# A change to a kernel

A Trainium2 kernel in raw Bass. Each change is traced through the code before it is run; then its result is given, and at the end why.

## The inputs

From the reference program:

~~~python
D_MODEL = 1024
BATCH = 1
SEQ = 512
DEPTH = 2
N_META = 16
N_EVEN = (DEPTH + 1) // 2
N_ODD = DEPTH // 2
LRU_WIDTH = D_MODEL // 2
LRU_HEADS = 4
LRU_HEAD_DIM = LRU_WIDTH // LRU_HEADS
CONV_WIDTH = 4
LRU_C = 8.0
MLA_HEADS = 8
MLA_NOPE = 64
MLA_ROPE = 32
MLA_V = 64
MLA_Q_RANK = D_MODEL // 4
MLA_KV_RANK = D_MODEL // 8
ATTN_BLOCK = 128
EVEN_IN = 2 * LRU_WIDTH + MLA_Q_RANK + MLA_KV_RANK + MLA_ROPE
EVEN_MIX = LRU_WIDTH + MLA_HEADS * MLA_V
RET_HEADS = 4
RET_QK_DIM = D_MODEL // RET_HEADS
RET_V_DIM = 2 * RET_QK_DIM
RET_CHUNK = 128
RET_IN = 2 * RET_HEADS * RET_QK_DIM + 2 * RET_HEADS * RET_V_DIM
RET_MIX = RET_HEADS * RET_V_DIM
D_FF = 4 * D_MODEL
ROPE_BASE = 10000.0
DN_ALPHA = (2 * DEPTH) ** 0.25
DN_BETA = (8 * DEPTH) ** -0.25
EPS = 1e-5
NEG_INF = -1e30
N_MIXERS = 2
N_CONV_LAYERS = (DEPTH + N_MIXERS - 1) // N_MIXERS
N_ATTN_LAYERS = DEPTH // N_MIXERS
CONV_WIDTH_2 = 3
N_HEADS = 16
KV_LATENT = 128
N_IDX_HEADS = 8
IDX_DIM = 64
TOPK_MAX = 256
def setup_inputs(seed=0):
    out = dict(first_inputs(seed))
    for name, value in second_inputs(seed + 1).items():
        if name != "x":
            out[name + "_2"] = value
    return out
def setup_inputs(seed=0):
    import zlib
    import numpy as np
    out = dict(_drawn_inputs(seed))
    spreads = {}
    factors = {'ev_b_rg_a': 8.0,
     'ev_b_rg_x': 8.0,
     'ev_q_norm_g': 8.0,
     'ev_kv_norm_g': 8.0,
     'kv_norm_g_2': 8.0,
     'kidx_ln_g_2': 8.0,
     'kidx_ln_b_2': 8.0,
     'router_bg_2': 8.0,
     'router_be_2': 7.974}
    for name, (base, spread) in spreads.items():
        noise = np.random.default_rng([zlib.crc32(name.encode()), seed]).standard_normal(out[name].shape)
        drawn = base * np.exp(spread * noise) if base else spread * noise
        out[name] = __import__('jax').numpy.asarray(drawn.astype(out[name].dtype))
    for name, factor in factors.items():
        out[name] = (out[name] * factor).astype(out[name].dtype)
    return out
~~~

## The kernel

This version passes the check below. Parts that the changes do not touch are left out, as marked.

~~~python
import math
from contextlib import ExitStack, nullcontext
import numpy as np
import concourse.bass as bass
from concourse import mybir
F = mybir.dt.float32
FR = mybir.dt.float32r
U = mybir.dt.uint32
I = mybir.dt.int32
ALU = mybir.AluOpType
ACT = mybir.ActivationFunctionType
AX = mybir.AxisListType.X
# ... lines 13 to 16 left out
SENT = -3.0e38
NSLOT = 5
# ... lines 19 to 21 left out
CAP = 64
NOV = 15
NB = 64 + NOV
NG = 4
BIG = 4096.0
# ... lines 27 to 29 left out
GROWS = ["ln1_g_2", "ln1_b_2", "ln2_g_2", "ln2_b_2"]
class Signal:
# ... lines 32 to 35 left out
    def mark(self, *keys, by=1):
        self.n += by
        for k in keys:
            self.at[k] = self.n
        return self.sem, by
    def land(self, *keys):
        return self.mark(*keys, by=16)
# ... lines 43 to 48 left out
        return key in self.at
class Rehearsal:
    def quiet(self, *a, **k):
# ... lines 52 to 58 stand in the diff
    def If(self, cond):
        return nullcontext()
class Engine:
# ... lines 62 to 66 left out
    def wait_ge(self, sem, n):
        if not self.real or self.seen.get(sem.name, 0) >= n:
            return
        assert n > 0, sem.name
        self.e.wait_ge(sem, n)
        self.seen[sem.name] = n
    def mm(self, o, l, r, start, stop):
        return self.e.matmul(o, l, r, start=start, stop=stop, skip_group_check=True)
# ... lines 75 to 82 left out
    def cp(self, o, i):
        return self.e.tensor_copy(o, i)
    def tt(self, o, a, b, op):
        return self.e.tensor_tensor(o, a, b, op)
    def ts(self, o, a, s1, s2, op0, op1=None):
        if op1 is None:
            return self.e.tensor_scalar(o, a, s1, None, op0)
        return self.e.tensor_scalar(o, a, s1, s2, op0, op1)
    def stt(self, o, a, s, b, op0, op1):
        return self.e.scalar_tensor_tensor(out=o, in0=a, scalar=s, in1=b, op0=op0, op1=op1)
# ... lines 93 to 96 left out
    def rsum(self, o, i):
        return self.e.reduce_sum(o, i, AX)
    def rmax(self, o, i):
        return self.e.reduce_max(o, i, AX)
    def scan(self, o, a, b):
        return self.e.tensor_tensor_scan(o, a, b, 0.0, ALU.mult, ALU.add)
    def dma(self, o, i):
        return self.e.dma_start(o, i)
# ... lines 105 to 111 left out
    def take(self, e, key):
        i = self.n % len(self.places)
        self.n += 1
        if self.holder[i] is not None:
            self.emptied(e, self.holder[i])
        self.holder[i] = key
        self.where[key] = self.places[i]
        return self.places[i]
    def drain(self, e):
        for i, key in enumerate(self.holder):
# ... lines 122 to 124 left out
def program(nc, A, out):
    ctx = ExitStack()
    with ctx:
# ... lines 128 to 131 left out
        ring = sb("ring", [128, NSLOT, 2048])
# ... lines 133 to 138 left out
        HX = place("hx", 8192, F, 0)
# ... lines 140 to 144 left out
        cst = sb("cst", [128, 1024])
        vrow = sb("vrow", [128, 128])
        VT = sb("VT", [128, 128])
        sm = sb("small", [128, 512])
        smu = sb("smallu", [128, 320], U)
        ps = ctx.enter_context(nc.psum_tensor("ps", [128, 4096], F))
        class Arena:
            def __init__(self, at=0):
                self.at = at
            def take(self, *dims):
                n = 1
                for d in dims:
                    n *= d
                v = AR[:, self.at:self.at + n]
                self.at += n
                assert self.at <= ARC, self.at
                if len(dims) == 2:
                    v = v.rearrange("p (a b) -> p a b", a=dims[0])
                if len(dims) == 3:
# ... lines 164 to 173 stand in the diff
            return ap.rearrange("p (a b) -> p a b", a=2)
        def split(u, T, p0=0, p1=128):
# ... lines 176 to 191 left out
        Xd = nc.dram_tensor("x_rows", (512, 1024), F, kind="Internal").ap()
        Yd = nc.dram_tensor("y_rows", (1024, 1024), F, kind="Internal").ap()
        Bd = nc.dram_tensor("bias_rows", (16, 640), F, kind="Internal").ap()
        const_in, vrow_in, x_in, rope_in, gate_in, grow_in = (
            signal(n + "_in") for n in ("const", "vrow", "x", "rope", "gate", "grow"))
        rot_in, decay_in, gb_in, bias_in, norm_in, rows_out, lut_in, lut_out, out_done = (
            signal(n) for n in ("rot_in", "decay_in", "gb_in", "bias_in", "norm_in", "rows_out", "lut_in", "lut_out",
                               "out_done"))
        slot_in = [signal(f"slot{i}_in") for i in range(NSLOT)]
        more_in = [signal(f"more{i}_in") for i in range(7)]
# ... lines 202 to 206 left out
        summed, turned, gated, normed, scored, weighed, ranked, upped, downed = (
            signal("pe_" + n) for n in
            ("summed", "turned", "gated", "normed", "scored", "weighed", "ranked", "upped", "downed"))
        act_emptied, dve_emptied = signal("act_emptied"), signal("dve_emptied")
        w_hi, w_lo, x_hi, x_lo, x_lo_pool = (signal(n) for n in ("w_hi", "w_lo", "x_hi", "x_lo", "x_lo_pool"))
        dve_init, dve_lru, dve_ln, dve_soft, dve_rot, dve_ret, dve_rows, dve_dsa, dve_route, dve_moe = (
            signal("dve_" + n) for n in
            ("init", "lru", "ln", "soft", "rot", "ret", "rows", "dsa", "route", "moe"))
        act_lru, act_ln, act_soft, act_ret, act_rows, act_dsa, act_moe = (
            signal("act_" + n) for n in ("lru", "ln", "soft", "ret", "rows", "dsa", "moe"))
        pool_lru, pool_ln, pool_rot, pool_rows, pool_moe = (
            signal("pool_" + n) for n in ("lru", "ln", "rot", "rows", "moe"))
        ov_pe, ov_act, ov_dve, ov_pool = ([signal(f"ov_{n}{l}") for l in range(2)] for n in ("pe", "act", "dve", "pool"))
# ... lines 220 to 226 left out
        U_ = {}
# ... lines 228 to 236 left out
        LOADS = []
# ... lines 238 to 275 left out
        FIRST = [len(LOADS)]
# ... lines 277 to 283 left out
        def load(e, n):
            srcs, _ = LOADS[n]
# ... lines 286 to 325 left out
        def dense(e, stage, cols, K, rhs, T, units, pair=True):
# ... lines 327 to 336 left out
            def by_lower(p, k, kn, kg, u, key):
                _, xl, _, ev = rhs(kg + k)
# ... lines 339 to 382 left out
        rb, onehot, lut = ar.take(16)[0:32], ar.take(2, 320)[0:32], ar.take(2, 320)[0:16]
        def start_sp(e):
            e.dma(cst[:, 0:768], A["c_mats"]).then_inc(*const_in.land())
            e.dma(cst[:, 768:1024], A["c_onesn"]).then_inc(*const_in.land("all"))
            X = A["x"][0]
# ... lines 388 to 411 left out
        def start_act(e):
            e.wait_ge(*dve_init["vrow"])
            r = 0
            for name, n in VROWS:
                a = A[name]
                a = a if len(a.shape) == 2 else a[0]
                if name == "ev_conv_w" or name == "conv_k_2":
                    src = a.rearrange("w (r c) -> (w r) c", c=128)
                else:
                    src = a.rearrange("l (r c) -> (l r) c", c=128)
# ... lines 422 to 435 left out
        def start_dve(e):
# ... lines 437 to 441 left out
            for f in range(8):
# ... lines 443 to 445 left out
                if f % 2 == 0:
                    e.wait_ge(*turned["x", f])
                    e.cp(hT[:, f, :], U_["x", f][:, 0:T1]).then_inc(*dve_emptied.mark(("x", f)))
                e.wait_ge(*x_hi["x", f])
                e.tt(HS[:, 1, f, :], hT[:, f, :], HS[:, 0, f, :].bitcast(F), ALU.subtract).then_inc(*x_lo.mark(("x", f)))
            e.wait_ge(*turned["vt"])
            e.cp(VT[:, :], U_["vt"][:, 0:128]).then_inc(*dve_emptied.mark("vt"))
            e.wait_ge(*summed["lut"])
            e.cp(lut, halves(U_["lut"][0:16, :])[:, :, 0:320]).then_inc(*dve_emptied.mark("lut"))
            e.wait_ge(*dve_emptied["vt"])
        def start_pool(e):
            e.wait_ge(*dve_init["eps"])
            e.wait_ge(*const_in["all"])
# ... lines 459 to 465 stand in the diff
        pR = ar.take(4, T1 + 3)
# ... lines 467 to 971 left out
        def half_x(l, hf):
            T = span(2 * l)[1]
            return lambda k: (BR[:, 0, k, 0:T], BR[:, 1, k, 0:T], x_hi["ff", l, hf, k], x_lo["ff", l, hf, k])
        def mlp_pe(e, units, l):
            for hf in range(2):
                T = span(2 * l)[1]
# ... lines 978 to 980 left out
        def mlp_act(e, l):
            T = span(2 * l)[1]
# ... lines 983 to 1000 left out
        def mlp_dve(e, l):
            T = span(2 * l)[1]
# ... lines 1003 to 1252 left out
        X = ar.take(4, 1024)
# ... lines 1254 to 1260 stand in the diff
            return bass.AP(a.tensor, off, [[0, parts], [1, n]])
        def backwards(a):
            (p, _), (_, n) = a.ap
            return bass.AP(a.tensor, a.offset + n - 1, [[p, 128], [-1, n]])
        def grid(a, *dims):
            return bass.AP(a.tensor, a.offset, [a.ap[0]] + [list(d) for d in dims])
        def rows_x(l):
            if l == 0:
                return lambda k: (HS[:, 0, k, 16:T1], HS[:, 1, k, 16:T1], x_hi["ln", 3, k], x_lo_pool["ln", 3, k])
            return lambda k: (HS[:, 0, k, 16:T1], HS[:, 1, k, 16:T1], x_hi["rows", k], x_lo["rows", k])
# ... lines 1271 to 1342 left out
        def centred(key, t):
            return act_rows["centred", key, t] if t % 2 else dve_rows["centred", key, t]
# ... lines 1345 to 1353 left out
        def factors(key, f):
            l, kind = key
# ... lines 1356 to 1368 left out
        def turn_dve(e, key, parts):
            for f in range(0, 8, 2):
                g, b = factors(key, f)
                e.wait_ge(*turned["x", key, 3, f])
                e.ts(xT(f), turn_bank(key, f), g, b, ALU.mult, ALU.add).then_inc(
                    *dve_emptied.mark(("bank", key, f // 2), ("xT", key, f)))
            if parts:
                for f in range(8):
                    e.wait_ge(*x_hi["rows", f])
                    e.tt(HS[:, 1, f, 16:T1], xT(f), HS[:, 0, f, 16:T1].bitcast(F), ALU.subtract).then_inc(
# ... lines 1379 to 1394 stand in the diff
                e.wait_ge(*ev)
            e.dma(GB[:, 0, :], spread(A[GROWS[2 * kind]], 1024 * l, 1024)).then_inc(*gb_in.land())
            e.dma(GB[:, 1, :], spread(A[GROWS[2 * kind + 1]], 1024 * l, 1024)).then_inc(*gb_in.land(key))
# ... lines 1398 to 1405 left out
        def finish_dve(e, l):
            for t in range(4):
                bn(e, t, 1)
                mean_dve(e, t, (l, 0))
# ... lines 1410 to 1417 stand in the diff
            bb = bias_row()
            e.wait_ge(*turned["turn", l, 6])
            e.dma(bb[:, 0:8], spread(A["router_bg_2"], 8 * l, 8)).then_inc(*bias_in.land())
            e.dma(bb[:, 8:72], spread(A["router_be_2"], 64 * l, 64)).then_inc(*bias_in.land(l))
            if l == 0:
                load_gb(e, (0, 0), summed[("proj", 0), 7])
            else:
                load_gb(e, (1, 0), pool_rows["x", 1, 3])
# ... lines 1426 to 1461 left out
        def conv_dve(e):
            for m in CMS:
# ... lines 1464 to 1466 left out
                if m >= 16:
# ... lines 1468 to 1477 left out
                    for j in (1, 2):
                        e.wait_ge(*dve_rows.now)
                        e.stt(v, ub[:, i, j:j + 512], vec("conv_k_2", 8 * j + f), v, ALU.mult, ALU.add).then_inc(
                            *dve_rows.mark(("conv", f)))
                if m < 8:
                    e.wait_ge(*summed["conv", m])
                    e.wait_ge(*dve_rows["conv", m])
                    e.tt(v, v, U_["conv", m][:, 0:512], ALU.mult).then_inc(*dve_emptied.mark(("conv", m)))
                    e.wait_ge(*x_hi["conv", m])
                    e.tt(YS[:, 1, m, 0:512], v, YS[:, 0, m, 0:512].bitcast(F), ALU.subtract).then_inc(
# ... lines 1488 to 1495 stand in the diff
            proj_dve(e, 0, 8)
            finish_dve(e, 0)
# ... lines 1498 to 1504 stand in the diff
        madd = ar.take(4, 512)
# ... lines 1506 to 1533 left out
        def tok_out(key, t, n):
            return U_[key, t // 2][:, 512 * (t % 2):512 * (t % 2) + n]
# ... lines 1536 to 1663 left out
        def dsa_dve(e):
# ... lines 1665 to 1696 left out
            for i in range(1, 4):
# ... lines 1698 to 1712 left out
                src = sc
                e.wait_ge(*dve_dsa["sc", i])
                for r in range(16):
# ... lines 1716 to 1719 left out
                    src = wk
# ... lines 1721 to 1752 left out
            for k in range(16):
                e.wait_ge(*x_hi["dsa", k])
                H_ = (HS, YS)[k // 8]
                e.tt(H_[:, 1, k % 8, 0:512], oT[k], H_[:, 0, k % 8, 0:512].bitcast(F), ALU.subtract).then_inc(
                    *x_lo.mark(("dsa", k)))
            proj_dve(e, 1, 16)
            finish_dve(e, 1)
        def dsa_pool(e):
            for h in range(16):
                i = h % 4
                src = bass.AP(Bd.tensor, 640 * h, [[1, 128], [1, 512]])
                e.wait_ge(*lut_out["all"])
                e.wait_ge(*dve_rows["y1", (0, 1), 3])
# ... lines 1766 to 1772 stand in the diff
            e.dma(G3[:, 128:192], spread(A["kidx_ln_g_2"], 0, 64)).then_inc(*norm_in.land())
            e.dma(G3[:, 192:256], spread(A["kidx_ln_b_2"], 0, 64)).then_inc(*norm_in.land("g"))
        ar.at = base
        xg = ar.take(NG, 512)
        xgT = ar.take(2, 4, 128)
        hs = ar.take(2, 256)
        hhT = ar.take(2, 2, CAP)
        yy = ar.take(3, 512)
        ovw = ar.take(3, 2048)
        ar.at = base
        yl = ar.take(6, 1024)
        YL = [(yl[:, 2 * t, :], yl[:, 2 * t + 1, :]) for t in range(3)] + [(HX[:, 0:1024], HX[:, 1024:2048])]
        flat = tmpA[:, :, :].rearrange("p a b -> p (a b)")
        at = [0]
        def tk(n):
            v = flat[:, at[0]:at[0] + n]
            at[0] += n
            assert at[0] <= 6 * T1
# ... lines 1791 to 1807 stand in the diff
        Yh = Yd.rearrange("a (b n) -> (a b) n", b=2)
        EW = [(A["exp_w1_2"][l], A["exp_w3_2"][l], A["exp_w2_2"][l]) for l in range(2)]
        def gate_of(l):
            return sm[:, 200 + 8 * l:208 + 8 * l]
        def over_of(l):
            return smu[:, 240 + 16 * l:256 + 16 * l].bitcast(I)
# ... lines 1814 to 1823 left out
            seq += [(0, e_), (1, e_), (2, e_ - 1)]
# ... lines 1825 to 1837 stand in the diff
        def moe_load(e, l, n):
            c, x = seq[n]
# ... lines 1840 to 1857 stand in the diff
                moe_load(e, l, n)
# ... lines 1859 to 1874 stand in the diff
            for o in range(4):
                q = e.tp(u[:, 128 * o:128 * o + 128], v[:, o, :], ident)
            return q
        def up_mm(e, units, key, xs, w1, w3):
            u = units.take(e, key)
            ends = []
            for k in range(8):
                for c, w in enumerate((w1, w3)):
                    q = e.mm(u[CAP * c:CAP * c + CAP, 512 * c:512 * c + 256],
                             xs[:, k % 4, CAP * (k // 4):CAP * (k // 4) + CAP], w[:, k, :], k == 0, k == 7)
# ... lines 1885 to 1903 left out
        def moe_pe(e, units, l):
            route_pe(e, units, l)
            for x in range(-1, 65):
# ... lines 1907 to 1911 left out
                if n < 64:
                    e.wait_ge(*xg_in[n % NG][l, n])
                    turn_rows(e, units, ("xgT", l, n), xg[:, n % NG, :]).then_inc(*turned.mark(("xgT", l, n)))
                if 0 <= x < 64:
# ... lines 1916 to 1920 left out
                    e.wait_ge(*dve_emptied["xgT", l, x])
# ... lines 1922 to 1927 stand in the diff
                    e.wait_ge(*wsignal(l, n)["moe", l, n])
# ... lines 1929 to 1934 left out
        def moe_act(e, l):
            e.wait_ge(*dve_route["x8", l])
            e.act(x8, x8, ACT.Exp).then_inc(*act_moe.mark(("x8", l)))
            e.wait_ge(*dve_route["t4", l])
            e.act(x4, t4, ACT.Exp).then_inc(*act_moe.mark(("x4", l)))
            for x in range(-1, 65):
                if x >= 1:
# ... lines 1942 to 1945 left out
                    e.acp(hhT[:, d % 2], halves(U_["hT", l, d][:, 0:2 * CAP])).then_inc(*act_emptied.mark(("hT", l, d)))
                if 0 <= x < 64:
                    e.wait_ge(*upped["w1", l, x])
                    if x >= 2:
# ... lines 1950 to 1958 stand in the diff
                    d = x - 1
                    e.wait_ge(*downed["left", l, d])
                    if d >= 3:
# ... lines 1962 to 2028 stand in the diff
                e.stt(ext, cnt, float(CAP * i), ext, ALU.is_gt, ALU.add).then_inc(*step.mark())
            e.wait_ge(*step.now)
# ... lines 2031 to 2086 stand in the diff
            e.tt(t4, t4, gs, ALU.mult).then_inc(*step.mark())
            e.wait_ge(*step.now)
            e.recip(wt[:, 0:4], t4).then_inc(*step.mark())
            e.wait_ge(*step.now)
            e.tt(wt[:, 4:8], wt[:, 0:4], x4, ALU.mult).then_inc(*step.mark(("gate", l)))
        def over_step(e, l, j):
            step = dve_moe
            if j < NOV:
                e.ts(jk, ovb, float(j), None, ALU.is_le).then_inc(*step.mark())
                e.wait_ge(*step.now)
                e.stt(jk, inc, float(j), jk, ALU.is_gt, ALU.mult).then_inc(*step.mark())
                e.wait_ge(*step.now)
                e.e.tensor_tensor_reduce(jk, jk, iota[:, 0:64], 1.0, 0.0, ALU.mult, ALU.add, oe[:, j:j + 1]).then_inc(
                    *step.mark())
                e.wait_ge(*step.now)
            elif j == NOV:
# ... lines 2103 to 2109 stand in the diff
                if n < 64:
# ... lines 2111 to 2126 stand in the diff
                    if d >= 3:
                        e.wait_ge(*yy_out[d % 3][l, d - 3])
                    e.cp(yy[CAP:2 * CAP, d % 3, :], U_["y", l, d][CAP:2 * CAP, 512:1024]).then_inc(
                        *dve_emptied.mark(("y", l, d)))
            over_run(e, l, over_dve)
            e.mset(sm[:, 242:243], 0.0).then_inc(*dve_moe.mark(("end", l)))
        def gather(e, dst, b):
            return e.e.indirect_dma_start(dst, None, Xh, bass.IndirectOffsetOnAxis(ap=ig[:, b:b + 1], axis=0),
                                          bounds_check=1023, oob_is_err=False)
# ... lines 2136 to 2145 stand in the diff
            e.wait_ge(*dve_route["ig", l])
# ... lines 2147 to 2153 stand in the diff
                    e.wait_ge(*turned["xgT", l, n])
                    gather(e, xg[:, n % NG, :], n + NG).then_inc(*xg_in[n % NG].land((l, n + NG)))
                if x >= 1:
                    d = x - 1
# ... lines 2158 to 2163 stand in the diff
            e.wait_ge(*dve_moe["over", l])
            n = e.e.value_load(over_of(l)[0:1, 15:16], min_val=0, max_val=NOV)
# ... lines 2166 to 2207 left out
        def over_act(e, l, j):
            e.wait_ge(*ov_pe[l]["w1", j])
            e.act(hs[CAP:2 * CAP, 0, :], U_["oup", l, j][0:CAP, 0:256], ACT.Silu).then_inc(*ov_act[l].mark(("silu", j)))
            e.wait_ge(*ov_pe[l]["hT", j])
            e.acp(hhT[:, 0], halves(U_["ohT", l, j][:, 0:2 * CAP])).then_inc(*ov_act[l].mark(("hT", j)))
            e.wait_ge(*ov_pe[l]["left", j])
            e.acp(yy[0:CAP, 0, :], U_["oy", l, j][0:CAP, 0:512]).then_inc(*ov_act[l].mark(("y", j)))
# ... lines 2215 to 2222 stand in the diff
            e.tt(d, d, U_["oup", l, j][CAP:2 * CAP, 512:768], ALU.mult).then_inc(*ov_dve[l].mark(("h", j)))
            e.wait_ge(*ov_pe[l]["right", j])
            e.cp(yy[CAP:2 * CAP, 0, :], U_["oy", l, j][CAP:2 * CAP, 512:1024]).then_inc(*ov_dve[l].mark(("y", j)))
            e.wait_ge(*ov_pool[l]["end", j])
        def over_pool(e, l, j):
            gather(e, xg[:, 0, :], 64 + j).then_inc(*ovx_in[l].land(j))
            e.wait_ge(*ov_act[l]["y", j])
            e.wait_ge(*ov_dve[l]["y", j])
            scatter(e, yy[:, 0, :], 64 + j).then_inc(*ovy_out[l].land(j))
# ... lines 2232 to 2369 left out
        def _(e):
            tensor(Engine(e, True))
        @block.scalar
        def _(e):
            scalar(Engine(e, True))
        @block.vector
        def _(e):
            vector(Engine(e, True))
        @block.gpsimd
        def _(e):
            pool(Engine(e, True))
        @block.sync
        def _(e):
            sync(Engine(e, True))
def constants():
    f = np.float32
    i = np.arange(128)
    mats = np.zeros((128, 768), f)
    mats[:, 0:128] = np.eye(128)
    mats[:, 128:256] = 1.0
    mats[:, 256:384] = np.where(i[None, :] > i[:, None], NEG, 0.0)
    mats[:, 384:512] = (i[:, None] < i[None, :])
    mats[:, 512:640] = i[None, :]
    for k in range(16):
        mats[80 + k, 640 + 64 + k] = -1.0
# ... lines 2395 to 2402 stand in the diff
    def angles(half):
        inv = np.power(f(10000.0), (-np.arange(half, dtype=f) / f(half)).astype(f)).astype(f)
# ... lines 2405 to 2412 left out
    lg = np.log(f(1.0) - np.power(f(2.0), (f(-5.0) - np.arange(4, dtype=f)))).astype(f)
# ... lines 2414 to 2419 left out
    onehot = (bucket[None, :] == np.arange(32)[:, None]).astype(f)
# ... lines 2421 to 2444 left out
~~~

## The check

Each version is built for the chip and then run in the instruction-level simulator with its race detector on. The run must end, and the outputs must be finite and agree with the reference within bounds. A version can fail by a data race, a semaphore race, a deadlock, NaN or inf, wrong values, a read of memory that it has not written, or a refusal by the build. The simulator fills memory that was never written with NaN and refuses most reads of bytes that still belong to an earlier tile.

## Change 1, to the kernel above

~~~diff
--- before.py
+++ after.py
@@ -52,7 +52,7 @@
         return self
     then_inc = wait_ge = matmul = transpose = activation = copy = tensor_copy = tensor_tensor = quiet
     tensor_scalar = scalar_tensor_tensor = reciprocal = memset = reduce_sum = reduce_max = dma_start = quiet
-    tensor_tensor_scan = tensor_tensor_reduce = bn_stats = bn_aggr = max = match_replace = quiet
+    tensor_tensor_scan = tensor_tensor_reduce = bn_stats = bn_aggr = max = max_index = match_replace = quiet
     indirect_dma_start = quiet
     def value_load(self, *a, **k):
         return 1
@@ -164,10 +164,9 @@
                     v = v.rearrange("p (a b c) -> p a b c", a=dims[0], b=dims[1])
                 return v
         ident, ones, tri, lstr, iota = (cst[:, i * 128:(i + 1) * 128] for i in range(5))
-        half = cst[:, 744:745]
-        slot_of = cst[:, 896:1024]
+        slot_of = cst[:, 896:960]
         rmat = cst[:, 640:736]
-        aid = cst[:, 736:744]
+        aid, empty = cst[:, 736:744], cst[:, 744:745]
         onesn = cst[:, 768:896]
         eps5, eps6 = sm[:, 0:1], sm[:, 1:2]
         def halves(ap):
@@ -459,7 +458,11 @@
             e.wait_ge(*dve_emptied["vt"])
             for i, name in enumerate(GROWS):
                 e.dma(vrow[16 * i:16 * i + 16, :], A[name].rearrange("l (r c) -> (l r) c", c=128)).then_inc(
-                    *grow_in.land("all"))
+                    *grow_in.land())
+            for l in range(2):
+                for i, name in enumerate(GROWS[0:2]):
+                    e.dma(sm[:, 384 + 16 * l + 8 * i:392 + 16 * l + 8 * i].rearrange("p (h o) -> p h o", h=2),
+                          A[name][l].rearrange("(h p o) -> p h o", h=2, o=4)).then_inc(*grow_in.land("all"))
             e.wait_ge(*dve_emptied["lut"])
             e.dma(Bd.rearrange("h (a b) -> h a b", a=2), lut).then_inc(*lut_out.land("all"))
         ar = Arena()
@@ -1254,7 +1257,7 @@
         GB = ar.take(2, 1024)
         base = ar.at
         VT2 = sm[:, 320:384]
-        r64, r8 = sm[:, 384:448], sm[:, 448:456]
+        GX = sm[:, 384:416].rearrange("p (l c) -> p l c", l=2)
         def xT(k):
             return hT[:, k, 16:T1]
         def spread(a, off, n, parts=128):
@@ -1379,16 +1382,14 @@
                         *x_lo.mark(("rows", f)))
         def turn_pool(e, key):
             e.wait_ge(*gb_in[key])
-            if key == (0, 1):
-                e.wait_ge(*x_lo["rows", 7])
+            e.wait_ge(*x_lo["rows", 7])
             for t in range(4):
                 x = X[:, t, :]
                 e.wait_ge(*turned["x", key, t, 7])
                 e.wait_ge(*centred(key, t))
                 e.tt(x, x, GB[:, 0, :], ALU.mult).then_inc(*pool_rows.mark())
                 e.wait_ge(*pool_rows.now)
-                e.tt(x, x, GB[:, 1, :], ALU.add).then_inc(*pool_rows.mark(("x",) + (KEYN[key],) + (t,)))
-        KEYN = {(0, 0): 0, (0, 1): 1, (1, 0): 2}
+                e.tt(x, x, GB[:, 1, :], ALU.add).then_inc(*pool_rows.mark(("x", 1, t)))
         def load_gb(e, key, *free):
             l, kind = key
             for ev in free:
@@ -1410,8 +1411,6 @@
             for t in range(4):
                 centre_dve(e, t, (l, 0))
             turn_dve(e, (l, 0), False)
-        def finish_pool(e, l):
-            turn_pool(e, (l, 0))
         def bias_row():
             return tmpA[:, 0, 288:360]
         def finish_sp(e, l):
@@ -1488,8 +1487,6 @@
                         *x_lo.mark(("conv", m)))
             e.wait_ge(*turned["vt2"])
             e.cp(VT2, U_["vt2"][:, 0:64]).then_inc(*dve_emptied.mark("vt2"))
-            e.ts(r64, iota[:, 0:64], -1.0, 64.0, ALU.mult, ALU.add).then_inc(*dve_rows.mark())
-            e.ts(r8, iota[:, 0:8], -1.0, 8.0, ALU.mult, ALU.add).then_inc(*dve_rows.mark())
             for t in range(4):
                 e.wait_ge(*turned["rows", t, 0])
                 e.cp(X[:, t, 0:512], U_["rows", t, 0][:, 0:512]).then_inc(*dve_emptied.mark(("rows", t, 0)))
@@ -1498,7 +1495,6 @@
         def conv_pool(e):
             e.wait_ge(*summed[("w2", 1, 1), 7])
             e.mset(ub[:, :, 0:2], 0.0).then_inc(*pool_rows.mark("pad"))
-            finish_pool(e, 0)
         ar.at = base - 2048
         oB = ar.take(8, 512)
         oT = [hT[:, k, 0:512] for k in range(8)] + [oB[:, k, :] for k in range(8)]
@@ -1766,7 +1762,6 @@
                 if h >= 4:
                     e.wait_ge(*dve_emptied["ds", 4 * (h - 4) + 3])
                 e.dma(TB[:, i, :], src).then_inc(*tb_in[i].land(h))
-            finish_pool(e, 1)
         def dsa_sp(e):
             e.wait_ge(*dve_rows["y1", (0, 1), 3])
             e.dma(G3[:, 0:128], spread(A["kv_norm_g_2"], 0, 128)).then_inc(*norm_in.land())
@@ -1791,17 +1786,15 @@
             return v
         lg = tk(4 * 72).rearrange("p (a b) -> p a b", a=4)
         bb = tk(72)
-        em, big, E_ = tk(256), tk(512), tk(512)
+        em, E_, EA, big = tk(256), tk(512), tk(512), tk(512)
         Es = tk(256).rearrange("p (a b) -> p a b", a=4)
-        cum = tk(320).rearrange("p (a b) -> p a b", a=5)
-        ext, inc, ovb, jk = tk(64), tk(64), tk(64), tk(64)
-        Pk, Bk = big[:, 0:256].rearrange("p (a b) -> p a b", a=2), em[:, 0:2 * NB].rearrange("p (a b) -> p a b", a=2)
-        g8, oh, x8 = tk(32), tk(32), tk(32)
-        m1, m2, gv, ev_, gs, t4, x4 = (tk(4) for _ in range(7))
-        eif, pos, ovk, qv = (tk(8) for _ in range(4))
-        bl = tk(8)
-        idv, idw, idx_ = tk(NB), tk(NB), tk(NB)
-        oe = tk(16)
+        cnt, ext, inc, ovb, jk = tk(64), tk(64), tk(64), tk(64), tk(64)
+        m8g, m8e, pen, x8 = (tk(32) for _ in range(4))
+        gf, t4, x4, gs = (tk(4) for _ in range(4))
+        ef, pos, ovk, qv, bl, oe = tk(8), tk(8), tk(8), tk(8), tk(8), tk(16)
+        idw = tk(64)
+        Bk = em[:, 0:128].rearrange("p (a b) -> p a b", a=8)
+        gix, eix = smu[:, 0:32], smu[:, 272:304]
         ig = smu[:, 32:32 + NB]
         isc = smu[:, 128:128 + NB]
         Xh = Xd.rearrange("a (b n) -> (a b) n", b=2)
@@ -1825,13 +1818,15 @@
         seq.append((2, 63))
         for n, what in enumerate(seq):
             ORDER[what] = n
+        def ring_slot(l, i):
+            return (FIRST[l] + (4 if i == 11 else i)) % NSLOT
         def wplace(l, n):
             i = n % 12
-            return ring[:, (FIRST[l] + i) % NSLOT] if i < NSLOT else (
-                HX[:, 2048 * (i - 5):2048 * (i - 4)] if i < 9 else ovw[:, i - 9, :])
+            return HX[:, 2048 * (i - 4):2048 * (i - 3)] if 4 <= i < 8 else (
+                ovw[:, i - 8, :] if 8 <= i < 11 else ring[:, ring_slot(l, i)])
         def wsignal(l, n):
             i = n % 12
-            return slot_in[(FIRST[l] + i) % NSLOT] if i < NSLOT else more_in[i - 5]
+            return more_in[i - 4] if 4 <= i < 11 else slot_in[ring_slot(l, i)]
         def wused(l, n):
             c, x = seq[n]
             return downed[l, x] if c == 2 else upped[l, x]
@@ -1840,18 +1835,18 @@
             W, v = EW[l][c][x], wplace(l, n)
             if n >= 12:
                 e.wait_ge(*wused(l, n - 12))
-            elif n < NSLOT:
-                kind, key = LOADS[FIRST[l] - NSLOT + n][1]
+            elif 4 <= n < 11:
+                e.wait_ge(*summed[("proj", l), 7])
+            else:
+                kind, key = LOADS[FIRST[l] - NSLOT + min(n, 4)][1]
                 e.wait_ge(*(w_lo[key] if kind == "lo" else summed[key]))
-            else:
-                e.wait_ge(*summed[("proj", l), 7])
             if c == 2:
                 src, dst = W.rearrange("(p o) n -> p o n", o=2), v.rearrange("p (o n) -> p o n", o=2)
             else:
                 src, dst = W.rearrange("(h p o) n -> p h (o n)", h=2, o=4), v.rearrange("p (h n) -> p h n", h=2)
             e.dma(dst, src).then_inc(*wsignal(l, n).land(("moe", l, n)))
         for i in range(NSLOT):
-            n = max(k for k in range(192) if k % 12 == i)
+            n = max(k for k in range(192) if k % 12 == (11 if i == 4 else i))
             before_load[FIRST[0] + i] = lambda n=n: [wused(0, n)]
         def moe_sp(e, l):
             for n in range(192):
@@ -1859,16 +1854,21 @@
         def route_pe(e, units, l):
             tok_pe(e, units, ("r", (l, 0)), 72, ("router", l))
             u = units.take(e, ("cum", l))
-            e.wait_ge(*dve_route["es", l])
-            for t in range(5):
-                o = u[:, 64 * t:64 * t + 64]
-                for i in range(min(t + 1, 4)):
-                    q = e.mm(o, lstr if i == t else ones, Es[:, i, :], i == 0, i == min(t, 3))
+            for i in range(4):
+                e.wait_ge(*dve_route["es", l, i])
+                e.mm(u[:, 64 * i:64 * i + 64], lstr, Es[:, i, :], i == 0, i == 3)
+                q = e.mm(u[:, 64 * i + 64:320].rearrange("p (a b) -> p a b", a=4 - i), ones,
+                         grid(Es[:, i, :], (0, 4 - i), (1, 64)), False, i == 3)
             q.then_inc(*ranked.mark(("cum", l)))
             u = units.take(e, ("idx", l))
+            e.wait_ge(*dve_route["onehot", l])
+            q = index_mm(e, u, 64, EA.rearrange("p (a b) -> p a b", a=8))
+            q.then_inc(*ranked.mark(("idx", l)))
+        def index_mm(e, u, n, rows):
             for c in range(8):
-                e.wait_ge(*dve_route["onehot", l, c])
-                e.mm(u[:, 0:NB], Pk[:, c % 2, :], Bk[:, c % 2, :], c == 0, c == 7).then_inc(*ranked.mark(("idx", l, c)))
+                for p in (0, CAP):
+                    q = e.mm(u[p:p + CAP, 0:n], big[:, 64 * c:64 * c + 64], rows[:, c, :], c == 0, c == 7)
+            return q
         def turn_rows(e, units, key, src):
             v = src.rearrange("s (p o) -> s o p", o=4)
             u = units.take(e, key)
@@ -1922,6 +1922,10 @@
                     a, b = up_mm(e, units, ("up", l, x), xgT[:, x % 2], *w)
                     a.then_inc(*upped.mark(("w1", l, x)))
                     b.then_inc(*upped.mark((l, x)))
+                if x == 3:
+                    u = units.take(e, ("more idx", l))
+                    e.wait_ge(*dve_route["more onehot", l])
+                    index_mm(e, u, 16, Bk).then_inc(*ranked.mark(("more idx", l)))
                 if x >= 1:
                     d = x - 1
                     n = ORDER[2, d]
@@ -1950,9 +1954,8 @@
                         e.wait_ge(*turned["hT", l, x - 2])
                     e.act(hs[CAP:2 * CAP, x % 2, :], U_["up", l, x][0:CAP, 0:256], ACT.Silu).then_inc(
                         *act_emptied.mark(("up", l, x)))
-                if x == 2:
+                if x == 16:
                     for t in range(4):
-                        e.wait_ge(*rows_out[l])
                         e.wait_ge(*pool_rows["x", 2 * l, 3])
                         e.act(X[:, t, :], X[:, t, :], ACT.Identity, scale=ALPHA).then_inc(*act_moe.mark(("alpha", l)))
                 if x >= 1:
@@ -1962,67 +1965,67 @@
                         e.wait_ge(*yy_out[d % 3][l, d - 3])
                     e.acp(yy[0:CAP, d % 3, :], U_["y", l, d][0:CAP, 0:512]).then_inc(*act_emptied.mark(("y", l, d)))
             over_run(e, l, over_act)
+        def rows_of(e, u, a, b, key):
+            e.ts(idw[:, 0:b - a], u, -1024.0, -1024.0, ALU.is_ge, ALU.mult).then_inc(*dve_route.mark())
+            e.wait_ge(*dve_route.now)
+            e.stt(ig[:, a:b], u, empty, idw[:, 0:b - a], ALU.add, ALU.add).then_inc(*dve_route.mark(key))
+            return e.ts(isc[:, a:b], u, empty, None, ALU.add)
         def route_dve(e, l):
+            step = dve_route
+            key = ("r", (l, 0))
+            i8, i64 = iota[:, 0:8], iota[:, 0:64]
+            def eight(v, t):
+                return v[:, 8 * t:8 * t + 8]
+            e.wait_ge(*bias_in[l])
+            for t in range(4):
+                G, et = lg[:, t, 0:8], em[:, 64 * t:64 * t + 64]
+                e.wait_ge(*summed[key, t])
+                e.tt(lg[:, t, :], tok_out(key, t, 72), bb, ALU.add).then_inc(*dve_emptied.mark((key, t // 2)))
+                e.wait_ge(*dve_emptied.now)
+                e.e.max(eight(m8g, t), G).then_inc(*step.mark())
+                e.wait_ge(*step.now)
+                e.e.max_index(eight(gix, t), eight(m8g, t), G).then_inc(*step.mark())
+                e.wait_ge(*step.now)
+                e.cp(gf[:, t:t + 1], gix[:, 8 * t:8 * t + 1]).then_inc(*step.mark())
+                e.wait_ge(*step.now)
+                e.ts(eight(pen, t), i8, gf[:, t:t + 1], SENT, ALU.not_equal, ALU.mult).then_inc(*step.mark())
+                e.wait_ge(*step.now)
+                e.tt(grid(et, (8, 8), (1, 8)), grid(lg[:, t, 8:72], (8, 8), (1, 8)), grid(eight(pen, t), (1, 8), (0, 8)),
+                     ALU.add).then_inc(*step.mark())
+                e.wait_ge(*step.now)
+                e.e.max(eight(m8e, t), et).then_inc(*step.mark())
+                e.wait_ge(*step.now)
+                e.e.max_index(eight(eix, t), eight(m8e, t), et).then_inc(*step.mark())
+                e.wait_ge(*step.now)
+                e.cp(ef[:, 2 * t:2 * t + 2], eix[:, 8 * t:8 * t + 2]).then_inc(*step.mark())
+                e.wait_ge(*step.now)
+                first = E_[:, 64 * t:64 * t + 64]
+                e.ts(first, i64, ef[:, 2 * t:2 * t + 1], None, ALU.is_equal).then_inc(*step.mark())
+                e.wait_ge(*step.now)
+                e.stt(Es[:, t, :], i64, ef[:, 2 * t + 1:2 * t + 2], first, ALU.is_equal, ALU.add).then_inc(
+                    *step.mark(("es", l, t)))
+            e.wait_ge(*step.now)
+            c64 = [(64, 8), (1, 64)]
+            e.tt(E_[:, 256:512], Es.rearrange("p a b -> p (a b)"), E_[:, 0:256], ALU.subtract).then_inc(*step.mark())
+            e.wait_ge(*step.now)
+            e.tt(grid(EA, *c64), grid(E_, *c64), grid(aid, (1, 8), (0, 64)), ALU.mult).then_inc(*step.mark())
+            e.wait_ge(*ranked["cum", l])
+            e.tt(grid(big, (256, 2), (1, 256)), grid(E_, (256, 2), (1, 256)), grid(U_["cum", l], (0, 2), (1, 256)),
+                 ALU.mult).then_inc(*step.mark())
+            e.wait_ge(*step.now)
+            e.rsum(pos, grid(big, *c64)).then_inc(*step.mark())
+            e.wait_ge(*step.now)
+            e.tt(grid(big, *c64), grid(slot_of, (0, 8), (1, 64)), grid(pos, (1, 8), (0, 64)), ALU.is_equal).then_inc(
+                *step.mark(("onehot", l)))
+            e.cp(cnt, U_["cum", l][:, 256:320]).then_inc(*dve_emptied.mark(("cum", l)))
+            e.tt(grid(x8, (8, 4), (1, 8)), lg[:, :, 0:8], grid(m8g, (8, 4), (0, 8)), ALU.subtract).then_inc(
+                *step.mark(("x8", l)))
+            e.tt(t4, grid(m8e[:, 1:2], (8, 4)), grid(m8e, (8, 4)), ALU.subtract).then_inc(*step.mark(("t4", l)))
+            e.wait_ge(*ranked["idx", l])
+            rows_of(e, U_["idx", l][:, 0:64], 0, 64, ("ig", l)).then_inc(*dve_emptied.mark(("idx", l)))
+        def more_index_dve(e, l):
             wt = gate_of(l)
             step = dve_route
-            def v48(a):
-                return grid(a, (8, 4), (1, 8))
-            def v464(a):
-                return grid(a, (64, 4), (1, 64))
-            def v864(a):
-                return grid(a, (64, 8), (1, 64))
-            def each(a, n):
-                return grid(a, (1, 4), (0, n))
-            r8b, r64b = grid(r8, (0, 4), (1, 8)), grid(r64, (0, 4), (1, 64))
-            G = lg[:, :, 0:8]
-            key = ("r", (l, 0))
-            for t in range(4):
-                e.wait_ge(*summed[key, t])
-                e.wait_ge(*bias_in[l])
-                e.tt(lg[:, t, :], tok_out(key, t, 72), bb, ALU.add).then_inc(*dve_emptied.mark((key, t // 2)))
-            e.wait_ge(*dve_emptied.now)
-            e.rmax(m1, G).then_inc(*step.mark())
-            e.wait_ge(*step.now)
-            e.tt(v48(x8), G, each(m1, 8), ALU.subtract).then_inc(*step.mark(("x8", l)))
-            e.tt(v48(g8), G, each(m1, 8), ALU.is_equal).then_inc(*step.mark())
-            e.wait_ge(*step.now)
-            e.tt(v48(g8), v48(g8), r8b, ALU.mult).then_inc(*step.mark())
-            e.wait_ge(*step.now)
-            e.rmax(gv, v48(g8)).then_inc(*step.mark())
-            e.wait_ge(*step.now)
-            e.tt(v48(oh), r8b, each(gv, 8), ALU.is_equal).then_inc(*step.mark())
-            e.wait_ge(*step.now)
-            e.ts(g8, oh, -SENT, SENT, ALU.mult, ALU.add).then_inc(*step.mark())
-            e88 = grid(em, (64, 4), (8, 8), (1, 8))
-            e.tt(e88, grid(lg[:, 0, 8:16], (72, 4), (8, 8), (1, 8)), grid(oh, (8, 4), (1, 8), (0, 8)), ALU.mult).then_inc(
-                *step.mark())
-            e.wait_ge(*step.now)
-            e.tt(e88, e88, grid(g8, (8, 4), (1, 8), (0, 8)), ALU.add).then_inc(*step.mark())
-            e.wait_ge(*step.now)
-            for k, mk in enumerate((m1, m2)):
-                ek_ = E_[:, 256 * k:256 * k + 256]
-                e.rmax(mk, v464(em)).then_inc(*step.mark())
-                e.wait_ge(*step.now)
-                e.tt(v464(big), v464(em), each(mk, 64), ALU.is_equal).then_inc(*step.mark())
-                e.wait_ge(*step.now)
-                e.tt(v464(big), v464(big), r64b, ALU.mult).then_inc(*step.mark())
-                e.wait_ge(*step.now)
-                e.rmax(ev_, v464(big)).then_inc(*step.mark())
-                e.wait_ge(*step.now)
-                e.tt(v464(ek_), r64b, each(ev_, 64), ALU.is_equal).then_inc(*step.mark())
-                e.ts(eif[:, 4 * k:4 * k + 4], ev_, -1.0, 64.0, ALU.mult, ALU.add).then_inc(*step.mark())
-                e.wait_ge(*step.now)
-                if k == 0:
-                    e.stt(em, ek_, SENT, em, ALU.mult, ALU.add).then_inc(*step.mark())
-                    e.wait_ge(*step.now)
-            e.tt(t4, m2, m1, ALU.subtract).then_inc(*step.mark(("t4", l)))
-            e.wait_ge(*act_moe["x8", l])
-            e.rsum(gs, v48(x8)).then_inc(*step.mark(("gs", l)))
-            e.tt(v464(Es[:, 0, :]), v464(E_[:, 0:256]), v464(E_[:, 256:512]), ALU.add).then_inc(*step.mark(("es", l)))
-            e.wait_ge(*ranked["cum", l])
-            e.cp(cum, U_["cum", l][:, 0:320].rearrange("p (a b) -> p a b", a=5)).then_inc(*dve_emptied.mark(("cum", l)))
-            e.wait_ge(*dve_emptied["cum", l])
-            cnt = cum[:, 4, :]
             e.ts(ext, cnt, float(CAP), None, ALU.is_gt).then_inc(*step.mark())
             for i in range(2, 512 // CAP):
                 e.wait_ge(*step.now)
@@ -2031,56 +2034,33 @@
             e.scan(inc, ones[:, 0:64], ext).then_inc(*step.mark())
             e.wait_ge(*step.now)
             e.tt(ovb, inc, ext, ALU.subtract).then_inc(*step.mark(("ovb", l)))
-            for k in range(2):
-                o = 256 * k
-                e.tt(v464(big[:, o:o + 256]), v464(E_[:, o:o + 256]), v464(cum[:, 0, :]), ALU.mult).then_inc(*step.mark())
             e.wait_ge(*step.now)
-            e.rsum(pos, v864(big)).then_inc(*step.mark())
+            c64 = [(64, 8), (1, 64)]
+            e.tt(grid(big, *c64), grid(E_, *c64), grid(ovb, (0, 8), (1, 64)), ALU.mult).then_inc(*step.mark())
             e.wait_ge(*step.now)
-            e.tt(v864(big), v864(E_), grid(ovb, (0, 8), (1, 64)), ALU.mult).then_inc(*step.mark())
-            e.wait_ge(*step.now)
-            e.rsum(ovk, v864(big)).then_inc(*step.mark())
-            e.wait_ge(*step.now)
+            e.rsum(ovk, grid(big, *c64)).then_inc(*step.mark())
             e.ts(qv, pos, float(CAP), None, ALU.is_ge).then_inc(*step.mark())
             for i in range(2, 512 // CAP):
                 e.wait_ge(*step.now)
                 e.stt(qv, pos, float(CAP * i), qv, ALU.is_ge, ALU.add).then_inc(*step.mark())
             e.wait_ge(*step.now)
             e.stt(pos, qv, -float(CAP), pos, ALU.mult, ALU.add).then_inc(*step.mark())
-            e.wait_ge(*step.now)
-            e.stt(bl, ovk, 63.0, qv, ALU.add, ALU.add).then_inc(*step.mark())
-            e.wait_ge(*step.now)
-            e.tt(bl, bl, eif, ALU.subtract).then_inc(*step.mark())
-            e.wait_ge(*step.now)
+            e.tt(bl, ovk, qv, ALU.add).then_inc(*step.mark())
             e.ts(qv, qv, 1.0, None, ALU.min).then_inc(*step.mark())
             e.wait_ge(*step.now)
             e.tt(bl, bl, qv, ALU.mult).then_inc(*step.mark())
             e.wait_ge(*step.now)
-            e.tt(bl, bl, eif, ALU.add).then_inc(*step.mark(("bl", l)))
+            e.ts(bl, bl, -1.0, None, ALU.add).then_inc(*step.mark())
             e.wait_ge(*step.now)
-            for c in range(8):
-                if c >= 2:
-                    e.wait_ge(*ranked["idx", l, c - 2])
-                e.ts(Pk[:, c % 2, :], slot_of, pos[:, c:c + 1], None, ALU.is_equal).then_inc(*step.mark())
-                e.ts(Bk[:, c % 2, :], iota[:, 0:NB], bl[:, c:c + 1], aid[:, c:c + 1], ALU.is_equal, ALU.mult).then_inc(
-                    *step.mark(("onehot", l, c)))
-            e.wait_ge(*ranked["idx", l, 7])
-            e.cp(idv, U_["idx", l][:, 0:NB]).then_inc(*dve_emptied.mark(("idx", l)))
-            e.wait_ge(*dve_emptied["idx", l])
-            e.ts(idw, idv, 0.0, BIG + 1.0, ALU.is_equal, ALU.mult).then_inc(*step.mark())
+            b16 = [(16, 8), (1, 16)]
+            e.tt(grid(em, *b16), grid(iota, (0, 8), (1, 16)), grid(bl, (1, 8), (0, 16)), ALU.is_equal).then_inc(
+                *step.mark())
             e.wait_ge(*step.now)
-            e.stt(idv, idv, -1.0, idw, ALU.add, ALU.add).then_inc(*step.mark())
-            e.wait_ge(*step.now)
-            e.ts(idx_, idv, 512.0, -512.0, ALU.is_ge, ALU.mult).then_inc(*step.mark())
-            e.wait_ge(*step.now)
-            e.tt(idx_, idx_, idv, ALU.add).then_inc(*step.mark())
-            e.wait_ge(*step.now)
-            e.ts(idx_, idx_, 2.0, half, ALU.mult, ALU.add).then_inc(*step.mark())
-            e.wait_ge(*step.now)
-            e.cp(ig, idx_).then_inc(*step.mark(("ig", l)))
-            e.ts(idw, idv, 2.0, half, ALU.mult, ALU.add).then_inc(*step.mark())
-            e.wait_ge(*step.now)
-            e.cp(isc, idw).then_inc(*step.mark(("isc", l)))
+            e.tt(grid(em, *b16), grid(em, *b16), grid(aid, (1, 8), (0, 16)), ALU.mult).then_inc(*step.mark())
+            e.tt(grid(big, *c64), grid(slot_of, (0, 8), (1, 64)), grid(pos, (1, 8), (0, 64)), ALU.is_equal).then_inc(
+                *step.mark(("more onehot", l)))
+            e.wait_ge(*act_moe["x8", l])
+            e.rsum(gs, grid(x8, (8, 4), (1, 8))).then_inc(*step.mark())
             e.wait_ge(*act_moe["x4", l])
             e.ts(t4, x4, 1.0, None, ALU.add).then_inc(*step.mark())
             e.wait_ge(*step.now)
@@ -2103,7 +2083,15 @@
                 e.cp(oe[:, 15:16], inc[:, 63:64]).then_inc(*step.mark())
                 e.wait_ge(*step.now)
                 e.cp(over_of(l), oe).then_inc(*step.mark(("over", l)))
+        def columns_dve(e, l, dst, src):
+            dst, src = (v.rearrange("p o (h s) -> p o h s", h=2) for v in (
+                dst, src[:, 0:512].rearrange("p (o n) -> p o n", o=4)))
+            g, b = (grid(GX[:, l, 8 * i:8 * i + 8], (1, 4), (4, 2), (0, CAP)) for i in range(2))
+            e.tt(dst, src, g, ALU.mult).then_inc(*dve_moe.mark())
+            e.wait_ge(*dve_moe.now)
+            return e.tt(dst, dst, b, ALU.add)
         def moe_dve(e, l):
+            e.wait_ge(*grow_in["all"])
             route_dve(e, l)
             for x in range(-1, 65):
                 n = x + 1
@@ -2111,16 +2099,21 @@
                     e.wait_ge(*turned["xgT", l, n])
                     if n >= 2:
                         e.wait_ge(*upped[l, n - 2])
-                    e.cp(xgT[:, n % 2], U_["xgT", l, n][:, 0:512].rearrange("p (a b) -> p a b", a=4)).then_inc(
-                        *dve_emptied.mark(("xgT", l, n)))
+                    columns_dve(e, l, xgT[:, n % 2], U_["xgT", l, n]).then_inc(*dve_emptied.mark(("xgT", l, n)))
                 if 0 <= x < 64:
                     d = hs[CAP:2 * CAP, x % 2, :]
                     e.wait_ge(*act_emptied["up", l, x])
                     e.wait_ge(*upped[l, x])
                     e.tt(d, d, U_["up", l, x][CAP:2 * CAP, 512:768], ALU.mult).then_inc(
                         *dve_moe.mark(("h", l, x)))
-                if x >= 3:
-                    over_step(e, l, x - 3)
+                if x == 2:
+                    more_index_dve(e, l)
+                if x == 3:
+                    e.wait_ge(*ranked["more idx", l])
+                    rows_of(e, U_["more idx", l][:, 0:NB - 64], 64, NB, ("more ig", l)).then_inc(
+                        *dve_emptied.mark(("more idx", l)))
+                if x >= 8:
+                    over_step(e, l, x - 8)
                 if x >= 1:
                     d = x - 1
                     e.wait_ge(*downed[l, d])
@@ -2136,10 +2129,18 @@
         def scatter(e, src, b):
             return e.e.indirect_dma_start(Yh, bass.IndirectOffsetOnAxis(ap=isc[:, b:b + 1], axis=0), src, None,
                                           bounds_check=2047, oob_is_err=False)
+        def rows_pool(e, l, t):
+            x = X[:, t, :]
+            e.wait_ge(*rows_out[l])
+            e.wait_ge(*gb_in[l, 0])
+            e.wait_ge(*turned["x", (l, 0), t, 7])
+            e.tt(x, x, GB[:, 0, :], ALU.mult).then_inc(*pool_rows.mark())
+            e.wait_ge(*pool_rows.now)
+            e.tt(x, x, GB[:, 1, :], ALU.add).then_inc(*pool_rows.mark(("x", 2 * l, t)))
         def moe_pool(e, l):
             for t in range(4):
-                e.wait_ge(*pool_rows["x", 2 * l, t])
-            e.dma(Xd.rearrange("(t p) n -> p t n", p=128), X[:, :, :]).then_inc(*rows_out.land(l))
+                e.wait_ge(*centred((l, 0), t))
+                e.dma(Xd[128 * t:128 * t + 128, :], X[:, t, :]).then_inc(*rows_out.land(l))
             e.wait_ge(*summed[("r", (l, 0)), 3])
             e.mset(xg[:, :, :], 0.0).then_inc(*pool_moe.mark())
             e.wait_ge(*pool_moe.now)
@@ -2147,7 +2148,7 @@
             e.wait_ge(*rows_out[l])
             for b in range(NG):
                 gather(e, xg[:, b, :], b).then_inc(*xg_in[b].land((l, b)))
-            e.wait_ge(*dve_route["isc", l])
+            e.wait_ge(*dve_emptied["idx", l])
             for x in range(-1, 65):
                 n = x + 1
                 if n + NG < 64 and n < 64:
@@ -2158,6 +2159,9 @@
                     e.wait_ge(*act_emptied["y", l, d])
                     e.wait_ge(*dve_emptied["y", l, d])
                     scatter(e, yy[:, d % 3, :], d).then_inc(*yy_out[d % 3].land((l, d)))
+                if x in (4, 7, 10, 13):
+                    rows_pool(e, l, (x - 4) // 3)
+            e.wait_ge(*dve_emptied["more idx", l])
             over_run(e, l, over_pool)
             e.mset(sm[:, 241:242], 0.0).then_inc(*pool_moe.mark(("end", l)))
         def over_run(e, l, block):
@@ -2215,8 +2219,7 @@
             e.wait_ge(*ov_pool[l]["end", j])
         def over_dve(e, l, j):
             e.wait_ge(*ov_pe[l]["xgT", j])
-            e.cp(xgT[:, 0], U_["oxT", l, j][:, 0:512].rearrange("p (a b) -> p a b", a=4)).then_inc(
-                *ov_dve[l].mark(("xgT", j)))
+            columns_dve(e, l, xgT[:, 0], U_["oxT", l, j]).then_inc(*ov_dve[l].mark(("xgT", j)))
             d = hs[CAP:2 * CAP, 0, :]
             e.wait_ge(*ov_act[l]["silu", j])
             e.wait_ge(*ov_pe[l]["w3", j])
@@ -2395,8 +2398,8 @@
         mats[64 + k, 640 + 80 + k] = 1.0
     for k in range(2):
         for t in range(4):
-            mats[:, 736 + 4 * k + t] = 512 * k + 128 * t + i + 1
-    mats[:, 744] = i >= CAP
+            mats[:, 736 + 4 * k + t] = 2 * (512 * k + 128 * t + i) - 2048
+    mats[:, 744] = 2048 + (i >= CAP)
     onesn = np.full((128, 256), 1.0 / 1024, f)
     p = i % CAP
     onesn[:, 128:256] = (8 * (p % 4 + 4 * (p // 32)) + p // 4 % 8)[None, :]
~~~

### Trace

**Step 1. Hunks in order.**
1. The rehearsal stub gains `max_index`.
2. `slot_of` narrows to `cst[:, 896:960]`; `half` becomes `empty` at column 744.
3. `start_pool` lands ln1 gains and biases in `sm[:, 384:416]`, on `grow_in`.
4. `GX` views those bytes; `r64` and `r8` go.
5. `turn_pool` waits `x_lo["rows", 7]` always and marks `("x", 1, t)`; `finish_pool` and its calls go.
6. The tmpA scratch is laid out anew, with `EA`, `m8g`, `m8e`; `gix` and `eix` are in `smu`.
7. `ring_slot`, `wplace`, `wsignal` and `moe_load` renumber 12 weight places.
8. `route_pe` regroups the cum matmuls; `index_mm` is new.
9. `moe_pe` takes a unit "more idx" at x == 3.
10. `moe_act` scales X at x == 16 instead of 2.
11. `route_dve` is rewritten; `rows_of` and `more_index_dve` are new.
12. `columns_dve` replaces the xgT copies in `moe_dve` and `over_dve`, marking `dve_moe`.
13. `over_step` moves from x-3 to x-8.
14. `moe_pool` stores centred X by four DMAs; `rows_pool` runs at x = 4, 7, 10, 13.
15. Constants `aid` and `empty` get new values.

**Step 2. Scratch size.** lg 288, bb 72, em 256, E_, EA and big 512 each, and Es 256 make 2408. The five 64-wide vectors bring 2728, the four 32-wide 2856, the four 4-wide 2872, five 8s and oe 2928, idw 2992. `HS[:, 0, k, 16:T1]` holds 512 columns, so T1 is 528 and the assertion limit is 3168. bb stays at 288:360, where `bias_row` puts it. In `smu`, gix 0:32, ig 32:111, isc 128:207, `over_of` 240:272 and eix 272:304 are disjoint. It fits.

**Step 3. Do the index values decode?** `aid` is 2·id − 2048, with id in 0..1023, so an occupied slot has u in −2048..−2. `isc = u + empty` gives 2·id + half, in 0..2047; an empty slot gives 2048 or 2049, past `bounds_check=2047`. For `ig`, id 511 has u = −1026, no correction, 1022 + half. Id 512 has u = −1024, corrected by −1024, giving 0 + half. Empty gives 1024 + half, past 1023. `pos` of 64 or more matches no `slot_of` value, so only the first 64 enter `idx`. For overflow, bl = (ovk + qv)·min(qv, 1) − 1 is −1 without overflow and matches no iota column. The arithmetic is sound.

**Step 4. Does the regrouped cum accumulate?** At i = 0, `lstr` starts block 0 and clears the bank's bits; the `ones` matmul with start False overwrites blocks 1..4, whose bits are clear. At i = 1, `lstr` adds to block 1 and `ones` to blocks 2..4; at i = 3 only block 4 is left for `ones`. The Trainium skill's page on PSUM states exactly this overwrite-where-clear rule for matmuls without `first_mm`. Width 320 stays in one bank. In `index_mm`, rows 0:64 and 64:128 are different quadrants, so the two starts at c == 0 do not clear each other.

**Step 5. Weight places.** For i = 4..7, `wplace` gives HX 0..8192; 8..10 give ovw 0..2; 0..3 and 11 give ring slots. `more_in[i - 4]` covers 0..6 of seven. n = 11 waits on `LOADS[FIRST[l] - NSLOT + 4]`, the last user of its slot, and `before_load` names the same residue. Consistent.

**Step 6. Row path.** The four Xd stores each wait `centred((l, 0), t)`, and `rows_out[l]` is the full total after all four. `rows_pool` writes X only after `rows_out[l]`, `gb_in[l, 0]` and `turned["x", (l, 0), t, 7]`. Its marks are `("x", 0, t)` and `("x", 2, t)`, the names ACT awaits as `pool_rows["x", 2 * l, 3]`. Pool at x = 13 needs ACT only to about x = 13, so x == 16 does not cycle. The GB load for (0, 1) is in lines left out. Whether earlier stages use `sm[:, 384:416]` is also left out.

**Step 7. Column factors.** `GX` holds column 4h + o from feature 512h + 4p + o. `turn_rows` takes feature 4p + o of a half row, and slots split as h·64 + s; `grid(..., (1, 4), (4, 2), (0, CAP))` walks o, h, s in that order. `dve_moe.now` orders the add after the multiply. Only one input is in PSUM.

**Step 8. "more idx" order.** DVE fills `more onehot` at x = 2, before it waits for ACT's early `x8` and `x4`. PE issues `index_mm` at x = 3 after `up` 3, and DVE at x = 3 waits `ranked["more idx", l]` after reading `up` 3. No cycle shows. `big` is rewritten only after `ranked["idx", l]` was awaited.

**Step 9. What does `columns_dve` do in the overflow block?** `over_dve` now calls `columns_dve(e, l, xgT[:, 0], U_["oxT", l, j])`, which contains `.then_inc(*dve_moe.mark())`. Every printed mark of the `over_*` bodies uses `ov_*[l]`, `ovx_in[l]` or `ovy_out[l]`, signals kept apart for these blocks. The blocks are run conditionally: `over_run` does `value_load(over_of(l)[0:1, 15:16], min_val=0, max_val=NOV)`, and the rehearsal's `If` is a null context that walks every body. The rest of `over_run` is left out.

`mark` does `self.n += by` when the code is traced, so each traced block adds 1 to the expected `dve_moe`, 15 if all j are traced. The chip increments it only in blocks taken.

**Step 10. Can all 15 blocks be taken?** There are 1024 assignments, and one expert gets at most 512, since a token's two experts differ. Overflow is the sum of ceil(cnt/64) − 1 over experts that get a token. Two experts of 512 give 7 + 7 = 14. More experts only subtract more. So at least one block is always skipped, usually many.

**Step 11. Who meets the shortfall?** After `over_run`, `e.mset(sm[:, 242:243], 0.0).then_inc(*dve_moe.mark(("end", l)))` records a value at least 1 above what the semaphore reaches; any wait on it hangs. Even without one, layer 1 runs `columns_dve` for n = 0: it increments, then `e.wait_ge(*dve_moe.now)` asks for the traced total, including the skipped marks. DVE then waits on its own semaphore, and the only increments still to come stand behind that wait in its own queue. No printed line resets `dve_moe` or makes up the increments.

**Step 12. Weighing.** The routing, index and weight-place changes check out on the printed lines. Left open are the GB load's place on the sync queue and early use of `sm[:, 384:416]`. The `dve_moe` mark inside a skipped block is met on every schedule, at the end of layer 0's MoE or at the first gathered block of layer 1's. The forecast is a run that never ends, with DVE, or a waiter on `("end", 0)`, held at a `dve_moe` value that is never reached.

Verdict before the run: it deadlocks (chance of passing: 6 in 100).

### Result

The version deadlocked.

~~~text
DeadlockException: Deadlock detected!
simulate(): machine quiescent with 64 timeline(s) still parked — deadlock:
  core 0 I-13250: parked on SemWait { wait: SyncWait { sync_type: semaphore, id: 170, ant_name: Some("s_dve_rows"), wait_mode: sem_ge_imm, wait_value: Some(56), wait_reg: None }, receive_overhead_ns: 29 }
  core 0 I-13
~~~

## Trying a fix

Steps 9 to 11 found the likely fault: skipped overflow blocks omit `dve_moe` marks. The cut message names a wait for 56 on `s_dve_rows`, likely downstream of that shortfall. The multiply needs a mark on `ov_dve[l]`; ordinary calls keep `dve_moe`. Only `over_dve` shows this slip.

~~~diff
--- before.py
+++ after.py
@@ -2084,10 +2084,10 @@
                 e.wait_ge(*step.now)
                 e.cp(over_of(l), oe).then_inc(*step.mark(("over", l)))
-        def columns_dve(e, l, dst, src):
+        def columns_dve(e, l, dst, src, step):
             dst, src = (v.rearrange("p o (h s) -> p o h s", h=2) for v in (
                 dst, src[:, 0:512].rearrange("p (o n) -> p o n", o=4)))
             g, b = (grid(GX[:, l, 8 * i:8 * i + 8], (1, 4), (4, 2), (0, CAP)) for i in range(2))
-            e.tt(dst, src, g, ALU.mult).then_inc(*dve_moe.mark())
-            e.wait_ge(*dve_moe.now)
+            e.tt(dst, src, g, ALU.mult).then_inc(*step.mark())
+            e.wait_ge(*step.now)
             return e.tt(dst, dst, b, ALU.add)
         def moe_dve(e, l):
@@ -2100,5 +2100,5 @@
                     if n >= 2:
                         e.wait_ge(*upped[l, n - 2])
-                    columns_dve(e, l, xgT[:, n % 2], U_["xgT", l, n]).then_inc(*dve_emptied.mark(("xgT", l, n)))
+                    columns_dve(e, l, xgT[:, n % 2], U_["xgT", l, n], dve_moe).then_inc(*dve_emptied.mark(("xgT", l, n)))
                 if 0 <= x < 64:
                     d = hs[CAP:2 * CAP, x % 2, :]
@@ -2220,5 +2220,5 @@
         def over_dve(e, l, j):
             e.wait_ge(*ov_pe[l]["xgT", j])
-            columns_dve(e, l, xgT[:, 0], U_["oxT", l, j]).then_inc(*ov_dve[l].mark(("xgT", j)))
+            columns_dve(e, l, xgT[:, 0], U_["oxT", l, j], ov_dve[l]).then_inc(*ov_dve[l].mark(("xgT", j)))
             d = hs[CAP:2 * CAP, 0, :]
             e.wait_ge(*ov_act[l]["silu", j])
~~~

Skipping a block now changes only `ov_dve[l]`, whose printed waits lie inside overflow blocks, so `dve_moe` reaches its traced total in both layers. Each block adds one to `ov_dve[l]`, and its keyed counts move with the trace. The patch takes no space. The remaining risks are a left-out early use of `sm[:, 384:416]`, the GB load's place in its queue, and a race or wrong value that the deadlock hid. Chance of passing: 77 in 100.

The patched version passed the check.

The pass bears out that the `dve_moe` mark in `over_dve` held up the run. The patched version was not run on a chip. The patch cures the fault and gives up no overlap and no part of the change: the add still waits for the multiply, now by `ov_dve[l]`. The try's "changes only `ov_dve[l]`" is too narrow: a skipped block also leaves out its increments of `ov_pe[l]`, `ov_act[l]`, `ov_pool[l]`, `ovw_in[l]`, `ovx_in[l]` and `ovy_out[l]`, as it did before the change. That the wait for 56 lay downstream was a guess at left-out lines. The printed lines show no other place to mend.

## Why change 1 failed

`mark` raises `self.n` when code is traced, and the chip raises the semaphore only when the instruction runs. A wait that still runs when a conditional block is skipped must therefore not count increments marked inside that block, unless something makes them up. The rule comes from the code's own counting. Before the change, `over_dve` copied with one `e.cp` and marked only `ov_dve[l]`, so skipped blocks left `dve_moe` alone.

A chip would hang too where a block is skipped (not run): the wait cannot be met, and the Trainium skill's "Debugging Trainium Hangs" lists unsatisfiable semaphore waits as a cause.

The trace in hindsight. The trace's forecast of a deadlock was right. Step 9 decided it, by finding the `dve_moe` mark inside the conditional block, and step 11 followed it to the stalled wait. Step 10, which the try's cause also cites, is false: "Two experts of 512 give 7 + 7 = 14. More experts only subtract more", and so "at least one block is always skipped". Counts of 449, 449 and 126 sum to 1024 and give 7 + 7 + 1 = 15, so all of `NOV` can be taken; the hang depends on the routing. Step 11's "at least 1 above" and step 12's "met on every schedule" rest on step 10 and hold only where a block is skipped. `over_run` is left out, so skipping was inferred from `value_load` and `If`. The pass of the patched version settles in the simulator the GB load for (0, 1) and the early use of `sm[:, 384:416]`.

To carry over. When a helper that marks a signal is shared with a block run conditionally, check that no wait that can run after the block was skipped counts its increments, or that something makes them up.
